# A change to a kernel

A Trainium2 kernel in raw Bass. Each change is traced through the code before it is run; then its result is given, and at the end why.

## The inputs

From the reference program:

~~~python
D_MODEL = 1024
BATCH = 1
SEQ = 512
DEPTH = 1
CHUNK = 64
N_META = 16
LN_EPS = 1e-5
RMS_EPS = 1e-6
HG_HEADS = 8
HG_DK = 128
HG_DV = D_MODEL // HG_HEADS
HG_K_WIDTH = HG_HEADS * HG_DK
HG_V_WIDTH = HG_HEADS * HG_DV
LRU_WIDTH = D_MODEL
LRU_BLOCKS = 8
LRU_BLOCK = LRU_WIDTH // LRU_BLOCKS
CONV_W = 4
LRU_C = 8.0
SPLIT_SIZES = (HG_K_WIDTH, HG_K_WIDTH, HG_V_WIDTH, HG_V_WIDTH, LRU_WIDTH, LRU_WIDTH, D_MODEL, D_MODEL)
IN_COLS = 2 * HG_K_WIDTH + 2 * HG_V_WIDTH + 2 * LRU_WIDTH + 2 * D_MODEL
N_EXPERTS = 64
TOP_K = 6
D_EXPERT = 256
D_SHARED = 256
ROUTED_SCALE = 2.5
EXPERT_BLOCK = 128
DEEPNORM_ALPHA = (2.0 * DEPTH) ** 0.25
DEEPNORM_BETA = (8.0 * DEPTH) ** -0.25
kernel_name = 'hybrid_hgrn2_rglru_moe_block'
~~~

The reference program's inputs, by name, type and shape:

~~~text
x: float32 [1, 512, 1024]
meta_tokens: float32 [16, 1024]
ln_in_g: float32 [1024]
ln_in_b: float32 [1024]
w_in: float32 [1, 1024, 8192]
b_in: float32 [1, 8192]
hg_lb_logits: float32 [2, 1024]
hg_norm_g: float32 [1, 128]
conv_w: float32 [1, 4, 1024]
conv_b: float32 [1, 1024]
lru_wa: float32 [1, 8, 128, 128]
lru_ba: float32 [1, 1024]
lru_wx: float32 [1, 8, 128, 128]
lru_bx: float32 [1, 1024]
lru_lambda: float32 [1, 1024]
w_out: float32 [1, 1024, 1024]
ln1_g: float32 [1, 1024]
ln1_b: float32 [1, 1024]
router_w: float32 [1, 1024, 64]
router_bias: float32 [1, 64]
we_gate: float32 [1, 64, 1024, 256]
we_up: float32 [1, 64, 1024, 256]
we_down: float32 [1, 64, 256, 1024]
ws_gate: float32 [1, 1024, 256]
ws_up: float32 [1, 1024, 256]
ws_down: float32 [1, 256, 1024]
ln2_g: float32 [1, 1024]
ln2_b: float32 [1, 1024]
~~~

## The kernel

This version passes the check below. Parts that the changes do not touch are left out, as marked.

~~~python
from contextlib import ExitStack
import numpy as np
import concourse.bass as bass
from concourse import mybir
P = 128
D = 1024
KB = D // P
META = 16
T = 512
TA = META + T
TT = T // P
HEADS = 8
GROUPS = 8
GQ, GF, GV, GO, GX, GL, GHG, GLRU = range(8)
W_ORDER = (GF, GQ, GV, GX, GO, GL, GHG, GLRU)
CHUNK = 64
SUB = 16
NSUB = CHUNK // SUB
NCH = T // CHUNK
# ... lines 20 to 24 left out
EXTRA = T * TOP_K // SLOTS
ITEMS = E + EXTRA
QUAD = 4
QUADS_MAX = ITEMS // QUAD
CHUNK_W = 2048
CHUNKS = 3
RAW = 6
FAR = 4096.0
ALPHA = 2.0 ** 0.25
# ... lines 34 to 42 stand in the diff
F32R = mybir.dt.float32r
BF16 = mybir.dt.bfloat16
I32 = mybir.dt.int32
AX = mybir.AxisListType.X
class Steps:
    def __init__(self, eng, sem, base=0):
        self.eng, self.sem, self.base, self.n = eng, sem, base, 0
    def __call__(self, ins):
        self.n += 1
        ins.then_inc(self.sem, 1)
        self.eng.wait_ge(self.sem, self.base + self.n)
    def add(self, ins):
        self.n += 1
        ins.then_inc(self.sem, 1)
    def sync(self):
        self.eng.wait_ge(self.sem, self.base + self.n)
def program(nc, a, out, stop=9, dbg=None):
    with ExitStack() as whole:
        sems = {}
        def sem(name):
            if name not in sems:
                sems[name] = whole.enter_context(nc.semaphore(name))
            return sems[name]
        top = [(nc.sbuf_base + 63) // 64 * 64]
        def sb(name, shape, dt=F32, at=None):
            size = int(np.prod(shape[1:])) * (2 if dt == BF16 else 4)
            if at is None:
                at = top[0]
                top[0] += (size + 63) // 64 * 64
                assert top[0] <= nc.sbuf_usable_end, (name, top[0])
            return nc.alloc_sbuf_tensor_at(name, shape, dt, offset=at)
# ... lines 74 to 81 left out
        mem["merged"] = sb("merged", [P, HEADS, T], at=raw_at + (RAW - 2) * CHUNK_W * 4)
# ... lines 83 to 90 left out
        mem["slot_of"] = sb("slot_of", [P, ITEMS + QUAD, TT])
# ... lines 92 to 106 left out
def front(nc, a, sem, sb, banks, mem, stop, dbg, top):
# ... lines 108 to 110 left out
    def sb_low(name, shape):
        at = low[0]
        low[0] += int(np.prod(shape[1:])) * 4
        assert low[0] <= top_low
        return sb(name, shape, at=at)
# ... lines 116 to 118 left out
    par = [sb(f"par{s}", [P, NCOL]) for s in range(2)]
# ... lines 120 to 124 left out
    def load_head(sp, j, s):
        for n in range(0, GROUPS, 2):
            sp.dma_start(w[s][:, n:n + 2], a["w_in"][j, :, n:n + 2]).then_inc(sem(f"w_here_{n // 2}_{s}"), 16)
            if n == 0:
                sp.dma_start(par[s][:], a["head_cols"][j]).then_inc(sem(f"par_here_{s}"), 16)
                sp.dma_start(vb[s][:], a["v_bias"][j]).then_inc(sem(f"par_here_{s}"), 16)
                sp.dma_start(lw[s][:], a["lru_w"][j]).then_inc(sem(f"lw_here_{s}"), 16)
    both = top[0]
    with nc.Block() as block:
# ... lines 134 to 156 left out
        def _(v):
# ... lines 158 to 166 left out
            for t in range(TT + 1):
                n = P if t < TT else META
                v.wait_ge(std_ready, t + 1)
                st(v.reciprocal(rs[0:n, t, 0:1], rs[0:n, t, 1:2]))
                v.tensor_scalar(xin[0:n, t], xin[0:n, t], mv[0:n, t, 0:1], rs[0:n, t, 0:1],
                                ALU.subtract, ALU.mult).then_inc(xn_ready, 1)
            v.wait_ge(consts, 64)
            for k in range(KB):
                v.wait_ge(tr_ready, k + 1)
                v.tensor_scalar(hT[:, k, META:TA], banks[k % 4][:, 0:T], cols[:, 0, k:k + 1],
# ... lines 177 to 182 left out
        def _(act):
            for t in range(TT + 1):
                n = P if t < TT else META
                act.wait_ge(var_ready, t + 1)
                act.activation(rs[0:n, t, 1:2], rs[0:n, t, 0:1], ACT.Sqrt).then_inc(std_ready, 1)
# ... lines 188 to 203 left out
            gst = Steps(pool, sem("pool_step"))
            pool.wait_ge(rows_here, 32)
            for t in range(TT):
                pool.wait_ge(xn_ready, t + 1)
                gst(pool.tensor_tensor(h_res[:, t], xin[:, t], g_row[:], ALU.mult))
                gst(pool.tensor_tensor(h_res[:, t], h_res[:, t], b_row[:], ALU.add))
    if stop <= 1:
        dump(nc, sem, dbg, hT[:, :, :])
# ... lines 212 to 218 stand in the diff
        b = sb_low("b", [P, TA])
        q = sb_low("q", [P, T])
        eq = sb_low("eq", [P, T])
        eb = sb_low("eb", [P, T])
        q_in = sb("q_in", [P, T])
        q_st = sb("q_st", [P, T])
        k_in = sb_low("k_in", [P, NSUB, NCH, CHUNK])
        k_st = sb("k_st", [P, TA])
# ... lines 227 to 231 left out
        S = sb_low("S", [P, NCH, P])
        o2 = sb("o2", [P, T])
        rms = sb("rms", [P, T])
        y = sb("y", [P, T])
        xr = sb("xr", [P, CONV_W - 1 + TA])
        xc = sb("xc", [P, TA])
        rr = sb("rr", [P, TA])
        ii = sb("ii", [P, TA])
        la = sb("la", [P, TA])
        pp = sb("pp", [P, TA])
        u = sb("u", [P, TA])
# ... lines 243 to 249 stand in the diff
        B5, B6 = banks[4], banks[5]
        halves = lambda t: t[:, :].rearrange("p (t h s) -> p t h s", t=TT, h=2)
        of_half = lambda bank: bank[:, 0:TT * CHUNK].rearrange("p (t s) -> p t s", t=TT)
        chunked = lambda t: t.rearrange("p (c s) -> p c s", c=NCH)
        per_head = ("f_done q_done v_done x_done o_done l_done hg_done lru_done kt_done ri_done sc_done "
                    "kv_done out_done rms_done").split()
# ... lines 256 to 261 stand in the diff
                    sp.wait_ge(sem("merged_done"), 2 * r + s - 1)
# ... lines 263 to 268 stand in the diff
                    def project(bank, g, meta_at=None, after=None):
                        n = W_ORDER.index(g)
                        pe.wait_ge(sem(f"w_here_{n // 2}_{s}"), 16 * r + 16)
                        for k in range(KB):
                            last = pe.matmul(bank[:, 0:T], w[s][:, n, k], hT[:, k, META:TA],
                                             start=(k == 0), stop=(k == KB - 1))
                        if meta_at is not None:
                            if after:
                                pe.wait_ge(sem(after), j + 1)
                            for k in range(KB):
# ... lines 279 to 290 stand in the diff
                        n = P if t < TT else META
                        if t == TT:
                            pe.wait_ge(sem("f_taken"), j + 1)
                        o = BV_[:, t * P:(t + 1) * P] if t < TT else B7[0:META, 128:256]
                        c0 = META + t * P if t < TT else 0
                        for k in range(KB):
# ... lines 297 to 303 stand in the diff
                    pe.wait_ge(sem("qk_ready"), j + 1)
                    for t in range(TT):
                        pe.transpose(B4[:, t * P:(t + 1) * P], k_st[:, META + t * P:META + (t + 1) * P], ident[:])
                    pe.wait_ge(sem("x_taken"), j + 1)
                    pe.transpose(B7[0:META, 256:384], k_st[:, 0:META], ident[:]).then_inc(pe_sem["kt_done"], 1)
                    pe.wait_ge(sem("q_taken"), j + 1)
                    project(BQ_, GL).then_inc(pe_sem["l_done"], 1)
                    pe.wait_ge(sem("xc_ready"), j + 1)
                    pe.wait_ge(sem(f"lw_here_{s}"), 16 * r + 16)
                    pe.wait_ge(sem("kt_taken"), j + 1)
                    for i, bank in enumerate((B5, B6)):
                        pe.matmul(bank[:, 0:T], lw[s][:, i], xc[:, META:TA], start=True, stop=True)
                        last = pe.matmul(B7[:, 32 + 16 * i:48 + 16 * i], lw[s][:, i], xc[:, 0:META],
                                         start=True, stop=True)
                    last.then_inc(pe_sem["ri_done"], 1)
                    pe.wait_ge(sem("kt_taken"), j + 1)
                    for c in range(NCH):
                        t, h0 = c // 2, CHUNK * (c % 2)
                        for i in range(NSUB):
                            last = pe.matmul(B4[h0:h0 + CHUNK, t * CHUNK + i * SUB:t * CHUNK + (i + 1) * SUB],
# ... lines 324 to 340 stand in the diff
                        t, h0 = c // 2, CHUNK * (c % 2)
                        o = (B4, B6)[c % 2][:, t * CHUNK:(t + 1) * CHUNK]
# ... lines 343 to 359 stand in the diff
                    act.wait_ge(pe_sem["q_done"], j + 1)
                    act.activation(eq[:], BQ_[:, 0:T], ACT.Sigmoid, bias=c(C_BQ)).then_inc(sem("sigq_ready"), 1)
                    act.wait_ge(sem("f_ready"), j + 1)
                    act.activation(u[:], f[:], ACT.Ln).then_inc(sem("lf_ready"), 1)
                    act.wait_ge(pe_sem["v_done"], j + 1)
                    act.activation(vm[:], B7[0:META, 128:256], ACT.Copy)
                    act.activation(vt[:].rearrange("p t c -> p (t c)"), BV_[:, 0:T], ACT.Copy).then_inc(sem("v_taken"), 1)
                    act.wait_ge(pe_sem["x_done"], j + 1)
                    act.activation(xr[:, 3:3 + META], B7[:, 16:16 + META], ACT.Identity, bias=c(C_BX))
                    act.activation(xr[:, 3 + META:3 + TA], BX_[:, 0:T], ACT.Identity, bias=c(C_BX)).then_inc(sem("x_taken"), 1)
                    act.wait_ge(sem("args_ready"), j + 1)
                    act.activation(eq[:], eq[:], ACT.Exp)
                    act.activation(eb[:], b[:, META:TA], ACT.Exp)
                    for i in range(NSUB):
                        n = SUB * (i + 1)
                        act.activation(k_in[:, i, :, 0:n], k_in[:, i, :, 0:n], ACT.Exp)
                    act.activation(k_st[:], k_st[:], ACT.Exp).then_inc(sem("exps_ready"), 1)
                    act.wait_ge(pe_sem["o_done"], j + 1)
                    act.activation(sg[0][:], BF_[:, 0:T], ACT.Sigmoid, bias=c(C_BG)).then_inc(sem("sigo_ready"), 1)
                    act.wait_ge(pe_sem["kt_done"], j + 1)
                    act.activation(kTm[:], B7[0:META, 256:384], ACT.Copy)
                    act.activation(kT[:].rearrange("p t c -> p (t c)"), B4[:, 0:T], ACT.Copy).then_inc(sem("kt_taken"), 1)
                    act.wait_ge(pe_sem["l_done"], j + 1)
                    act.activation(gx[:], BQ_[:, 0:T], ACT.Identity, bias=c(C_BL)).then_inc(sem("l_taken"), 1)
                    act.wait_ge(pe_sem["ri_done"], j + 1)
                    act.activation(rr[:, 0:META], B7[:, 32:48], ACT.Sigmoid, bias=c(C_BA))
# ... lines 386 to 433 stand in the diff
                    v.wait_ge(sem("lf_ready"), j + 1)
                    st(v.tensor_tensor_scan(b[:], reset[:], u[:], 0.0, ALU.mult, ALU.add))
                    b4 = b[:, META:TA].rearrange("p (c i s) -> p c i s", c=NCH, i=NSUB)
                    mid = b4[:, :, :, SUB // 2 - 1:SUB // 2]
                    v.wait_ge(sem("q_taken"), j + 1)
                    st.add(v.tensor_tensor(eq[:].rearrange("p (c i s) -> p (c i) s", c=NCH, i=NSUB),
                                           b4.rearrange("p c i s -> p (c i) s"),
                                           mid.rearrange("p c i s -> p (c i) s").broadcast_to([P, NCH * NSUB, SUB]),
                                           ALU.subtract))
                    bc = chunked(b[:, META:TA])
                    for i in range(NSUB):
                        n = SUB * (i + 1)
                        st.add(v.tensor_tensor(k_in[:, i, :, 0:n], mid[:, :, i].broadcast_to([P, NCH, n]),
                                               bc[:, :, 0:n], ALU.subtract))
                    st.add(v.tensor_tensor(chunked(k_st[:, META:TA]), bc[:, :, CHUNK - 1:CHUNK].broadcast_to([P, NCH, CHUNK]),
                                           bc, ALU.subtract))
                    st(v.tensor_tensor(k_st[:, 0:META], b[:, META - 1:META].broadcast_to([P, META]), b[:, 0:META],
                                       ALU.subtract))
                    v.sem_inc(sem("args_ready"), 1)
                    v.wait_ge(sem("x_taken"), j + 1)
                    st(v.tensor_scalar(xc[:], xr[:, 3:3 + TA], c(C_W3), c(C_CB), ALU.mult, ALU.add))
                    for i in range(3):
                        ins = v.scalar_tensor_tensor(xc[:], xr[:, i:i + TA], c(C_W0 + i), xc[:], ALU.mult, ALU.add)
                        if i < 2:
                            st(ins)
                        else:
                            ins.then_inc(sem("xc_ready"), 1)
                    v.wait_ge(sem("exps_ready"), j + 1)
                    st.add(v.tensor_tensor(q_in[:], q[:], eq[:], ALU.mult))
                    st.add(v.tensor_tensor(q_st[:], q[:], eb[:], ALU.mult))
                    kc = chunked(kk[:, META:TA])
                    for i in range(NSUB):
                        n = SUB * (i + 1)
                        st.add(v.tensor_tensor(k_in[:, i, :, 0:n], k_in[:, i, :, 0:n], kc[:, :, 0:n], ALU.mult))
                    st(v.tensor_tensor(k_st[:], k_st[:], kk[:], ALU.mult))
# ... lines 469 to 475 stand in the diff
                    v.wait_ge(pe_sem["sc_done"], j + 1)
                    v.tensor_tensor(sc[:], B4[:, 0:TT * CHUNK].rearrange("p (t c) -> p t c", t=TT),
                                    cmask[:].rearrange("p (a c) -> p a c", a=1).broadcast_to([P, TT, CHUNK]),
                                    ALU.mult).then_inc(sem("sc_ready"), 1)
                    v.wait_ge(pe_sem["kv_done"], j + 1)
                    st(v.tensor_copy(S[:, 0], B7[:, 384:512]))
                    for n in range(1, NCH):
                        ins = v.scalar_tensor_tensor(S[:, n], S[:, n - 1], eb[:, n * CHUNK - 1:n * CHUNK],
                                                     (B5, B6)[(n - 1) % 2][:, (n - 1) // 2 * P:((n - 1) // 2 + 1) * P], ALU.mult, ALU.add)
                        if n < NCH - 1:
# ... lines 486 to 527 stand in the diff
                    assert st.n == N, st.n
    if stop <= 2:
        dump(nc, sem, dbg, merged[:, :, :])
def load_chunk(sp, a, raw, sem, slot, expert, c):
    src = a["w_gate_up"][expert, :, c] if c < 2 else a["w_down"][expert]
    return sp.dma_start(raw[:, slot], src).then_inc(sem(f"raw_here_{slot}"), 16)
def out_and_route(nc, a, sem, sb, banks, pair, mem, stop, dbg):
    ident, ones, acc, merged, raw = (mem[n] for n in ("ident", "ones", "acc", "merged", "raw"))
    x_hi, x_lo = mem["x_hi"], mem["x_lo"]
    w_out = sb("w_out", [P, HEADS, D])
    g1 = sb("g1", [P, D])
    b1 = sb("b1", [P, D])
    h1T = sb("h1T", [P, KB, T])
# ... lines 541 to 544 left out
    aT = sb("aT", [P, 2, T])
# ... lines 546 to 548 left out
    before = sb("before", [P, P])
# ... lines 550 to 555 left out
    with nc.Block() as block:
# ... lines 557 to 574 left out
        def _(pe):
            for t in range(TT):
                if t >= 2:
                    pe.wait_ge(sem("mix_taken"), t - 1)
                for n in range(2):
                    if t == 0:
                        pe.wait_ge(for_out[n], 16)
                    for j in range(HEADS):
                        last = pe.matmul(banks[2 * (t % 2) + n][:, :], merged[:, j, t * P:(t + 1) * P],
                                         w_out[:, j, n * 512:(n + 1) * 512], start=(j == 0), stop=(j == HEADS - 1))
# ... lines 585 to 593 left out
        def _(v):
            st = Steps(v, sem("ln1_step"))
            v.wait_ge(sem("ln1_here"), 32)
            def normed(t):
                v.wait_ge(sem("std1_ready"), t + 1)
                st(v.reciprocal(rs[:, t, 0:1], rs[:, t, 1:2]))
                st(v.tensor_scalar(acc[:, t], acc[:, t], mv[:, t, 0:1], rs[:, t, 0:1], ALU.subtract, ALU.mult))
                st(v.tensor_tensor(acc[:, t], acc[:, t], g1[:], ALU.mult))
                v.tensor_tensor(acc[:, t], acc[:, t], b1[:], ALU.add).then_inc(sem("h1_ready"), 1)
            def part_lo(t):
                v.wait_ge(sem("x_hi_ready"), t + 1)
                v.tensor_tensor(x_lo[:, t], acc[:, t].rearrange("p (q k) -> p k q", k=KB), x_hi[:, t].bitcast(F32),
                                ALU.subtract)
# ... lines 607 to 620 left out
        def _(act):
            for t in range(TT):
                act.wait_ge(sem("var1_ready"), t + 1)
                act.activation(rs[:, t, 1:2], rs[:, t, 0:1], ACT.Sqrt).then_inc(sem("std1_ready"), 1)
# ... lines 625 to 649 left out
    with nc.Block() as block:
        R, PO, W_, SM = banks[0], banks[1], banks[6], banks[7]
# ... lines 652 to 708 left out
        def _(act):
            act.wait_ge(sem("logits_done"), 1)
            act.activation(sc[:].rearrange("p t e -> p (t e)"), R[:, 0:TT * E], ACT.Sigmoid).then_inc(sem("scores_ready"), 1)
# ... lines 712 to 717 left out
        def _(v):
# ... lines 719 to 740 left out
            st(v.reciprocal(norm[:, :, 1], norm[:, :, 0]))
# ... lines 742 to 756 left out
            st(v.tensor_scalar(d1[:], iota[:, 0:EXTRA], cnt[:, 2:3], None, ALU.subtract))
# ... lines 758 to 768 left out
            st.add(v.tensor_scalar(mem["slot_of"][:, 0:ITEMS].rearrange("p i t -> p t i"),
                                   R[:, 0:TT * ITEMS].rearrange("p (t i) -> p t i", t=TT), FAR, None, ALU.subtract))
            w3 = mem["weight_of"][:].rearrange("p i t n -> p t i n")
            left = [W_[:, 0:TT * ITEMS].rearrange("p (t i) -> p t i", t=TT), left1[:], left2[:]]
            for n in range(3):
                st(v.tensor_copy(w3[:, :, :, n], left[n]))
                if n < 2:
                    st(v.tensor_tensor(left[n + 1], left[n], w3[:, :, :, n], ALU.subtract))
# ... lines 777 to 780 left out
            st(v.tensor_scalar(q2[:, 14:15], q2[:, 13:14], float(E // QUAD), None, ALU.add))
# ... lines 782 to 784 left out
def experts(nc, a, sem, sb, banks, pair, mem, stop, dbg):
# ... lines 786 to 788 left out
    xg = sb("xg", [P, QUAD, KB, 2, SLOTS], F32R)
# ... lines 790 to 793 left out
    Sr = sb("Sr", [P, TT, QUAD, SLOTS], F32R)
    Sb = sb("Sb", [P, TT, QUAD, 2, SLOTS], BF16)
    ST = [sb(f"ST{n}", [P, TT, P], F32R) for n in range(QUAD)]
    wcol = sb("wcol", [P, QUAD])
    y = [sb(f"y{n}", [P, D], F32R) for n in range(QUAD)]
# ... lines 799 to 803 left out
    def quads(eng):
        return eng.value_load(mem["quads"][0:1, 0:1], min_val=E // QUAD, max_val=QUADS_MAX)
    with nc.Block() as block:
        @block.sync
        def _(sp):
# ... lines 809 to 816 left out
            for i in range(2, QUAD):
                load(i, i, i)
            n_quads = quads(sp)
            with sp.Fori(1, n_quads) as q:
                for u in range(QUAD):
                    e = sp.value_load(mem["expert_of"][0:1, bass.ds(QUAD * q + u, 1)], min_val=0, max_val=E - 1)
                    load(QUAD * q + u, u, e)
            for c in range(2):
                sp.wait_ge(sem(f"raw_here_{c}"), 32 * n_quads)
                sp.sem_inc(sem(f"raw_here_{c}"), 16)
        @block.tensor
        def _(pe):
# ... lines 829 to 850 left out
                    last.then_inc(sem("gate_up_half"), 1)
            def turn(i):
                pe.wait_ge(sem("gu_ready"), i + 1)
                for m in range(4):
                    last = pe.matmul(TR[:, m * SLOTS:(m + 1) * SLOTS], gu[:, m * P:(m + 1) * P], two[:],
                                     start=True, stop=True)
                last.then_inc(sem("tr_done"), 1)
            def down(i, u):
# ... lines 859 to 865 stand in the diff
                            last = pe.matmul(Y[u % 2][:, n * 512:(n + 1) * 512], flat(a_in[:, j, pa]),
                                             split[2][:, pw, j * D + n * 512:j * D + (n + 1) * 512],
                                             start=(j == 0 and m == 0), stop=(j == 1 and m == 2))
                last.then_inc(sem("y_done"), 1)
            def scatter(q, g0, g1):
                for g in range(g0, g1):
                    t, n = g // 2, g % 2
                    pe.wait_ge(sem("sum_free"), 2 * TT * q + g + 1)
                    for u in range(QUAD):
                        last = pe.matmul(SUM[g % 2][:, :], ST[u][:, t], y[u][:, n * 512:(n + 1) * 512],
                                         start=(u == 0), stop=(u == QUAD - 1))
                    last.then_inc(sem("sum_done"), 1)
            def slots_turned(q):
                pe.wait_ge(sem("S_built"), q + 1)
                pe.wait_ge(sem("sum_free"), 2 * TT * q + 2 * TT + 2)
                for u in range(QUAD):
                    for t in range(TT):
                        at = (u % 2) * 512 + t * P
                        pe.transpose(XG[u // 2].bitcast(BF16)[:, at:at + P], flat(Sb[:, t, u]), ident_b[:])
                        last = pe.matmul(WC[:, (u * TT + t) * 3:(u * TT + t) * 3 + 3], flat(Sb[:, t, u]),
# ... lines 886 to 902 stand in the diff
                gate_up(i + 1, 1)
                slots_turned(q)
# ... lines 905 to 920 stand in the diff
            eng.wait_ge(sem(f"raw_here_{n % RAW}"), 16 * (2 * q + n // RAW) + 16)
            return raw[:, n % RAW]
        def xg_out(k):
            return xg[:, :, k].rearrange("p u a s -> p a u s")
        def xg_in(k):
            return XG[k % 2].rearrange("p (a u s) -> p a u s", a=2, u=QUAD)
        @block.scalar
        def _(act):
            def split_hi(q, u, c):
# ... lines 930 to 936 stand in the diff
                    act.wait_ge(sem("x_done"), KB * r + k + 1)
                    act.activation(xg_out(k), xg_in(k), ACT.Copy).then_inc(sem("xg_act"), 1)
            for c in range(2):
                split_hi(0, 0, c)
            take_x(0)
            with act.Fori(0, quads(act)) as q:
                for u in range(QUAD):
                    i = QUAD * q + u
                    act.wait_ge(sem("gate_up_half"), 2 * i + 1)
                    split_hi(q, u + 1, 0)
                    act.wait_ge(sem("gate_up_half"), 2 * i + 2)
                    act.activation(gu[:], GU[:, :], ACT.Copy).then_inc(sem("gu_ready"), 1)
                    split_hi(q, u + 1, 1)
                    if u == 1:
                        act.wait_ge(sem("st_done"), q + 1)
                        for m in range(2):
# ... lines 953 to 959 stand in the diff
                    act.wait_ge(sem("tr_done"), i + 1)
                    act.activation(flat(act_s[:]), TR[:, 0:2 * SLOTS], ACT.Silu).then_inc(sem("silu2_ready"), 1)
                take_x(q + 1)
                y_first(q, QUAD * q + QUAD - 1, QUAD - 1)
        def split_lo(eng, q, u, c, cols, name):
            eng.wait_ge(sem(f"hi{c}_ready"), QUAD * q + u + 1)
            n = CHUNKS * u + c
            eng.tensor_tensor(split[c][:, 1, cols], raw[:, n % RAW, cols], split[c][:, 0, cols].bitcast(F32),
                              ALU.subtract).then_inc(sem(name), 1)
        @block.vector
        def _(v):
            def build(r):
                at = slot_of[:, bass.ds(QUAD * r, QUAD)].rearrange("p u t -> p t u")\
                    .rearrange("p t (u s) -> p t u s", s=1)
                row = iota[:].rearrange("p (t u s) -> p t u s", t=1, u=1)
                v.tensor_tensor(Sr[:], row.broadcast_to([P, TT, QUAD, SLOTS]), at.broadcast_to([P, TT, QUAD, SLOTS]),
# ... lines 976 to 982 left out
            def y_second(i, u):
                v.wait_ge(sem("y_hi_ready"), i + 1)
                v.scalar_tensor_tensor(y[u][SLOTS:P], Y[u % 2][SLOTS:P, :], wcol[SLOTS:P, u:u + 1],
                                       y[u][SLOTS:P].bitcast(F32), ALU.mult, ALU.subtract).then_inc(sem("y_ready"), 1)
# ... lines 987 to 993 left out
            v.sem_inc(sem("sum_free"), 2)
# ... lines 995 to 997 left out
            n_quads = quads(v)
            with v.Fori(0, n_quads) as q:
                for u in range(QUAD):
                    i = QUAD * q + u
# ... lines 1002 to 1007 left out
                    if u == 1:
                        v.wait_ge(sem("st_done"), q + 1)
                        v.tensor_reduce(wcol[:], WC[:, 0:QUAD * TT * 3].rearrange("p (u n) -> p u n", u=QUAD), AX,
                                        ALU.add).then_inc(sem("wcol_ready"), 1)
                        for m in range(2):
                            ins = v.tensor_copy(ST[2 + m][:].rearrange("p t c -> p (t c)"),
                                                XG[1].bitcast(BF16)[:, m * 512:(m + 1) * 512])
                        ins.then_inc(sem("ST_dve"), 1)
# ... lines 1016 to 1024 left out
                    v.tensor_tensor(a_in[:, :, 1], twice, a_in[:, :, 0].bitcast(F32), ALU.subtract)\
# ... lines 1026 to 1029 left out
                y_second(QUAD * q + QUAD - 1, QUAD - 1)
            add_up(n_quads, 0, 8)
        @block.gpsimd
        def _(pool):
            def lo(q, u, c):
                split_lo(pool, q, u, c, slice(LD, CHUNK_W), f"lo{c}_pool")
            def copies(r):
                for m in range(2):
                    ins = pool.tensor_copy(Sb[:, :, :, m], Sr[:].bitcast(F32))
                ins.then_inc(sem("S_built"), 1)
            pool.wait_ge(sem("S_half"), 1)
            copies(0)
            for c in range(2):
                lo(0, 0, c)
# ... lines 1044 to 1050 stand in the diff
                    lo(q, u + 1, 1)
                    if u == 2:
                        pool.wait_ge(sem("S_half"), q + 2)
                        pool.wait_ge(sem("st_done"), q + 1)
                    lo(q, u, 2)
                    if u == 2:
                        copies(q + 1)
def output_norm(nc, a, sem, sb, mem, out):
# ... lines 1059 to 1064 left out
    with nc.Block() as block:
# ... lines 1066 to 1074 left out
        def _(act):
            for t in range(TT):
                act.wait_ge(sem("var2_ready"), t + 1)
                act.activation(rs[:, t, 1:2], rs[:, t, 0:1], ACT.Sqrt).then_inc(sem("std2_ready"), 1)
        @block.vector
        def _(v):
# ... lines 1081 to 1087 left out
            for t in range(TT):
# ... lines 1089 to 1091 left out
                st(v.reciprocal(rs[:, t, 0:1], rs[:, t, 1:2]))
                st(v.tensor_scalar(acc[:, t], acc[:, t], mv[:, t, 0:1], rs[:, t, 0:1], ALU.subtract, ALU.mult))
# ... lines 1094 to 1101 left out
            sp.wait_ge(sem("dumped"), 16)
def layout(i):
    w = {}
    w["x"] = i["x"][0]
    w["meta"] = i["meta_tokens"]
    w["w_in"] = i["w_in"][0].reshape(P, KB, GROUPS, HEADS, P).transpose(3, 0, 2, 1, 4)[:, :, list(W_ORDER)]
    b = i["b_in"][0].reshape(GROUPS, HEADS, P)
    lb = i["hg_lb_logits"].reshape(2, HEADS, P)
# ... lines 1110 to 1117 stand in the diff
    w["norm_rows"] = np.stack([i["ln_in_g"], i["ln_in_b"], i["ln1_g"][0], i["ln1_b"][0], i["ln2_g"][0], i["ln2_b"][0]])
    w["ident"] = np.eye(P, dtype=np.float32)
    s, t = np.arange(P)[:, None] % CHUNK, np.arange(CHUNK)[None]
    w["cmask"] = (s <= t).astype(np.float32)
    r = np.ones((P, TA), np.float32)
    r[:, 0] = 0
    r[:, META::CHUNK] = 0
    w["reset"] = r
    w["w_out"] = i["w_out"][0].reshape(HEADS, P, D).transpose(1, 0, 2)
    w["router_w"] = i["router_w"][0].reshape(P, KB, E)
    w["router_bias"] = i["router_bias"]
    w["ws_gate_up"] = np.concatenate([i["ws_gate"][0], i["ws_up"][0]], axis=1).reshape(P, KB, 2 * F)
    w["ws_down"] = i["ws_down"][0].reshape(2, P, D).transpose(1, 0, 2)
    w["w_gate_up"] = np.concatenate([i["we_gate"][0], i["we_up"][0]], axis=2).reshape(E, P, 2, CHUNK_W)
    w["w_down"] = i["we_down"][0].reshape(E, 2, P, D).transpose(0, 2, 1, 3).reshape(E, P, CHUNK_W)
    n = np.arange(P)
    w["before"] = (n[:, None] < n[None]).astype(np.float32)
    w["before2"] = w["before"] * (n[:, None] // E == n[None] // E).astype(np.float32)
    w["onehot"] = np.concatenate([np.tile(np.eye(E, dtype=np.float32), (2, 1)), np.zeros((P, EXTRA), np.float32)], axis=1)
    w["two"] = np.tile(np.eye(SLOTS, dtype=np.float32), (2, 1))
    w["iota"] = np.broadcast_to(np.arange(SLOTS, dtype=np.float32), (P, SLOTS))
    w["e_col"] = (n % E).astype(np.float32).reshape(P, 1)
    w["steps64"] = np.broadcast_to(np.arange(1, 13, dtype=np.float32) * SLOTS, (P, 12))
    w["steps4"] = np.broadcast_to(np.arange(12, dtype=np.float32) * QUAD, (P, 12))
    return {k: np.ascontiguousarray(v) for k, v in w.items()}
def kernel(**inputs):
    import concourse.bacc as bacc
    from concourse.bass_utils import run_bass_kernel_spmd
    arrays = {f"in_{n}": v for n, v in layout({n: np.asarray(v) for n, v in inputs.items()}).items()}
# ... lines 1147 to 1149 left out
    out = nc.dram_tensor("out", (T, D), F32, kind="ExternalOutput").ap()
    program(nc, aps, out)
    result = run_bass_kernel_spmd(nc, [arrays], core_ids=[0])
    return result.results[0]["out"].reshape(1, T, D)
~~~

## The check

Each version is built for the chip and then run in the instruction-level simulator with its race detector on. The run must end, and the outputs must be finite and agree with the reference within bounds. A version can fail by a data race, a semaphore race, a deadlock, NaN or inf, wrong values, a read of memory that it has not written, or a refusal by the build. The simulator fills memory that was never written with NaN and refuses most reads of bytes that still belong to an earlier tile.

## Change 1, to the kernel above

~~~diff
--- before.py
+++ after.py
@@ -34,9 +34,9 @@
 LN_EPS, RMS_EPS = 1e-5, 1e-6
 ROUTED_SCALE = 2.5
 GELU_A, GELU_B = 0.044715, 2.0 * 0.7978845608028654
-(C_BQ, C_BF, C_BG, C_BX, C_BL, C_BHG, C_BLRU, C_L0, C_L1, C_NG, C_W0, C_W1, C_W2, C_W3, C_CB,
- C_BA, C_BI, C_LAM) = range(18)
-NCOL = 18
+(C_BQ, C_BF, C_BG, C_BX, C_BL, C_BHG, C_BLRU, C_NG, C_W0, C_W1, C_W2, C_W3, C_CB, C_BA,
+ C_BI) = range(15)
+NCOL = 15
 ALU = mybir.AluOpType
 ACT = mybir.ActivationFunctionType
 F32 = mybir.dt.float32
@@ -212,7 +212,10 @@
         return
     top[0] = both
     with nc.Block() as block:
-        lb = sb("lb", [P, 4])
+        all_cols = sb("all_cols", [P, 3, HEADS])
+        lam = sb("lam", [P, 6, HEADS])
+        derived = sb("derived", [P, HEADS, 4])
+        own = [sb(f"own{s}", [P, 4]) for s in range(2)]
         sig_f = sb_low("sig_f", [P, TA])
         f = sb_low("f", [P, TA])
         kk = sb_low("kk", [P, TA])
@@ -243,7 +246,6 @@
         gx = sb("gx", [P, T])
         gt = sb("gt", [P, T])
         sg = [sb(f"sg{i}", [P, T]) for i in range(3)]
-        lam = sb("lam", [P, 8])
         eps = sb("eps", [P, 1])
         BF_, BQ_, BV_, BX_ = banks[0], banks[1], banks[2], banks[3]
         B4, B7 = banks[6], banks[7]
@@ -256,6 +258,7 @@
         pe_sem = {n: sem("pe_" + n) for n in per_head}
         @block.sync
         def _(sp):
+            sp.dma_start(all_cols[:], a["all_cols"]).then_inc(sem("all_cols_here"), 16)
             load_head(sp, 1, 1)
             with sp.Fori(1, HEADS // 2) as r:
                 for s in range(2):
@@ -263,6 +266,8 @@
                     load_head(sp, 2 * r + s, s)
         @block.tensor
         def _(pe):
+            for name in ("o_taken", "ri_taken", "l_taken", "hg_taken", "lru_taken"):
+                pe.sem_inc(sem(name), 1)
             with pe.Fori(0, HEADS // 2) as r:
                 for s in range(2):
                     j = 2 * r + s
@@ -279,12 +284,12 @@
                                 last = pe.matmul(B7[:, meta_at:meta_at + META], w[s][:, n, k],
                                                  hT[:, k, 0:META], start=(k == 0), stop=(k == KB - 1))
                         return last
-                    pe.wait_ge(sem("o_taken"), j)
-                    pe.wait_ge(sem("ri_taken"), j)
+                    pe.wait_ge(sem("o_taken"), j + 1)
+                    pe.wait_ge(sem("ri_taken"), j + 1)
                     project(BF_, GF, 0).then_inc(pe_sem["f_done"], 1)
-                    pe.wait_ge(sem("l_taken"), j)
+                    pe.wait_ge(sem("l_taken"), j + 1)
                     project(BQ_, GQ).then_inc(pe_sem["q_done"], 1)
-                    pe.wait_ge(sem("hg_taken"), j)
+                    pe.wait_ge(sem("hg_taken"), j + 1)
                     pe.wait_ge(sem(f"w_here_{W_ORDER.index(GV) // 2}_{s}"), 16 * r + 16)
                     pe.wait_ge(sem(f"par_here_{s}"), 32 * r + 32)
                     for t in range(TT + 1):
@@ -297,7 +302,7 @@
                             pe.matmul(o, hT[:, k, c0:c0 + n], w[s][:, W_ORDER.index(GV), k], start=(k == 0), stop=False)
                         last = pe.matmul(o, ones[0:1, 0:n], vb[s][:], start=False, stop=True)
                     last.then_inc(pe_sem["v_done"], 1)
-                    pe.wait_ge(sem("lru_taken"), j)
+                    pe.wait_ge(sem("lru_taken"), j + 1)
                     project(BX_, GX, 16, "v_taken").then_inc(pe_sem["x_done"], 1)
                     pe.wait_ge(sem("f_taken"), j + 1)
                     project(BF_, GO).then_inc(pe_sem["o_done"], 1)
@@ -324,17 +329,15 @@
                                              k_in[:, i, c], q_in[:, c * CHUNK + i * SUB:c * CHUNK + (i + 1) * SUB],
                                              start=True, stop=True)
                     last.then_inc(pe_sem["sc_done"], 1)
-                    pe.wait_ge(sem("v_taken"), j + 1)
-                    project(BV_, GHG).then_inc(pe_sem["hg_done"], 1)
-                    pe.wait_ge(sem("ri_taken"), j + 1)
+                    pe.wait_ge(sem("ri_taken"), j + 2)
                     pe.matmul(B7[:, 384:512], kTm[:], vm[:], start=True, stop=True)
                     for c in range(NCH - 1):
                         t, h0 = c // 2, CHUNK * (c % 2)
                         last = pe.matmul((B5, B6)[c % 2][:, t * P:(t + 1) * P], kT[h0:h0 + CHUNK, t],
                                          vt[h0:h0 + CHUNK, t], start=True, stop=True)
                     last.then_inc(pe_sem["kv_done"], 1)
-                    pe.wait_ge(sem("x_taken"), j + 1)
-                    project(BX_, GLRU).then_inc(pe_sem["lru_done"], 1)
+                    pe.wait_ge(sem("v_taken"), j + 1)
+                    project(BV_, GHG).then_inc(pe_sem["hg_done"], 1)
                     pe.wait_ge(sem("sc_ready"), j + 1)
                     pe.wait_ge(sem("S_ready"), j + 1)
                     for c in range(NCH):
@@ -343,17 +346,20 @@
                         pe.matmul(o, vt[h0:h0 + CHUNK, t], sc[h0:h0 + CHUNK, t], start=True, stop=False)
                         last = pe.matmul(o, S[:, c], q_st[:, c * CHUNK:(c + 1) * CHUNK], start=False, stop=True)
                     last.then_inc(pe_sem["out_done"], 1)
+                    pe.wait_ge(sem("x_taken"), j + 1)
+                    project(BX_, GLRU).then_inc(pe_sem["lru_done"], 1)
                     pe.wait_ge(sem("o2_ready"), j + 1)
                     pe.matmul(B5[:, 0:T], ones[:], o2[:], start=True, stop=True).then_inc(pe_sem["rms_done"], 1)
         @block.scalar
         def _(act):
             act.wait_ge(sem("eps_ready"), 1)
+            act.wait_ge(sem("lam_ready"), 1)
+            act.activation(lam[:, 1], lam[:, 0], ACT.Exp)
+            act.activation(derived[:, :, 0], derived[:, :, 1], ACT.Sigmoid).then_inc(sem("elam_ready"), 1)
             with act.Fori(0, HEADS // 2) as r:
                 for s in range(2):
                     j = 2 * r + s
                     c = lambda n: par[s][:, n:n + 1]
-                    act.wait_ge(sem("lbd_ready"), j + 1)
-                    act.activation(lb[:, 1:2], lb[:, 0:1], ACT.Sigmoid).then_inc(sem("lb_ready"), 1)
                     act.wait_ge(pe_sem["f_done"], j + 1)
                     act.activation(sig_f[:, 0:META], B7[:, 0:META], ACT.Sigmoid, bias=c(C_BF))
                     act.activation(sig_f[:, META:TA], BF_[:, 0:T], ACT.Sigmoid, bias=c(C_BF)).then_inc(sem("f_taken"), 1)
@@ -386,48 +392,59 @@
                     act.activation(rr[:, META:TA], B5[:, 0:T], ACT.Sigmoid, bias=c(C_BA))
                     act.activation(ii[:, 0:META], B7[:, 48:64], ACT.Sigmoid, bias=c(C_BI))
                     act.activation(ii[:, META:TA], B6[:, 0:T], ACT.Sigmoid, bias=c(C_BI)).then_inc(sem("ri_taken"), 1)
+                    act.wait_ge(sem("ri_taken"), j + 2)
                     act.wait_ge(sem("gelu_arg"), j + 1)
                     act.activation(gt[:], gt[:], ACT.Sigmoid, scale=GELU_B).then_inc(sem("gelu_sig"), 1)
+                    act.activation(la[:], rr[:], ACT.Exp, scale=own[s][:, 2:3])
+                    act.activation(pp[:], rr[:], ACT.Tanh, scale=own[s][:, 3:4]).then_inc(sem("a_ready"), 1)
                     act.wait_ge(pe_sem["hg_done"], j + 1)
                     act.activation(sg[1][:], BV_[:, 0:T], ACT.Sigmoid, bias=c(C_BHG)).then_inc(sem("hg_taken"), 1)
-                    act.wait_ge(pe_sem["lru_done"], j + 1)
-                    act.activation(sg[2][:], BX_[:, 0:T], ACT.Sigmoid, bias=c(C_BLRU)).then_inc(sem("lru_taken"), 1)
-                    act.wait_ge(sem("lam_ready"), j + 1)
-                    act.activation(lam[:, 1:2], lam[:, 0:1], ACT.Exp).then_inc(sem("elam_ready"), 1)
-                    act.wait_ge(sem("c8_ready"), j + 1)
-                    act.wait_ge(sem("ri_taken"), j + 1)
-                    act.activation(la[:], rr[:], ACT.Exp, scale=lam[:, 3:4]).then_inc(sem("a_ready"), 1)
-                    act.activation(pp[:], rr[:], ACT.Tanh, scale=lam[:, 4:5]).then_inc(sem("a_ready"), 1)
-                    act.wait_ge(sem("u2_ready"), j + 1)
-                    act.activation(pp[:], pp[:], ACT.Sqrt, scale=2.0).then_inc(sem("u_root"), 1)
                     act.wait_ge(pe_sem["out_done"], j + 1)
                     act.activation(halves(o2)[:, :, 0], of_half(B4), ACT.Square)
                     act.activation(halves(o2)[:, :, 1], of_half(B6), ACT.Square).then_inc(sem("o2_ready"), 1)
+                    act.wait_ge(pe_sem["lru_done"], j + 1)
+                    act.activation(sg[2][:], BX_[:, 0:T], ACT.Sigmoid, bias=c(C_BLRU)).then_inc(sem("lru_taken"), 1)
+                    act.wait_ge(sem("u2_ready"), j + 1)
+                    act.activation(pp[:], pp[:], ACT.Sqrt, scale=2.0).then_inc(sem("u_root"), 1)
                     act.wait_ge(pe_sem["rms_done"], j + 1)
                     act.activation(rms[:], B5[:, 0:T], ACT.Sqrt, bias=eps[:], scale=1.0 / P).then_inc(sem("rms_ready"), 1)
         @block.vector
         def _(v):
-            N = 64
+            N = 42
             st0 = Steps(v, sem("dve2_step"))
             st0.add(v.memset(k_in[:], 0.0))
             st0.add(v.memset(xr[:, 0:3], 0.0))
             v.memset(eps[:], RMS_EPS).then_inc(sem("eps_ready"), 1)
-            st0.sync()
+            v.wait_ge(sem("all_cols_here"), 16)
+            st0(v.tensor_scalar(lam[:, 5], all_cols[:, 0], -1.0, None, ALU.mult))
+            st0.add(v.tensor_scalar(lam[:, 2], lam[:, 5], 0.0, None, ALU.max))
+            st0.add(v.tensor_tensor(derived[:, :, 1], all_cols[:, 1], all_cols[:, 2], ALU.subtract))
+            st0(v.tensor_tensor(lam[:, 0], lam[:, 5], all_cols[:, 0], ALU.min))
+            v.sem_inc(sem("lam_ready"), 1)
+            v.wait_ge(sem("elam_ready"), 1)
+            e_, t_, s2, ac = lam[:, 1], lam[:, 3], lam[:, 4], lam[:, 5]
+            st0.add(v.tensor_scalar(derived[:, :, 1], derived[:, :, 0], -1.0, 1.0, ALU.mult, ALU.add))
+            st0(v.tensor_scalar(t_, e_, 2.0, None, ALU.add))
+            st0(v.reciprocal(t_, t_))
+            st0(v.tensor_tensor(t_, t_, e_, ALU.mult))
+            st0(v.tensor_tensor(s2, t_, t_, ALU.mult))
+            st0(v.tensor_scalar(ac, s2, 2.0 / 15, 2.0 / 13, ALU.mult, ALU.add))
+            for n in (11, 9, 7, 5, 3, 1):
+                st0(v.tensor_tensor(ac, ac, s2, ALU.mult))
+                st0(v.tensor_scalar(ac, ac, 2.0 / n, None, ALU.add))
+            st0(v.tensor_tensor(ac, ac, t_, ALU.mult))
+            st0(v.tensor_tensor(ac, ac, lam[:, 2], ALU.add))
+            st0.add(v.tensor_scalar(derived[:, :, 2], ac, -8.0, None, ALU.mult))
+            st0(v.tensor_scalar(derived[:, :, 3], ac, 8.0, None, ALU.mult))
             with v.Fori(0, HEADS // 2) as r:
                 for s in range(2):
                     j = 2 * r + s
                     st = Steps(v, sem("dve2_step"), N * j + st0.n)
                     c = lambda n: par[s][:, n:n + 1]
                     v.wait_ge(sem(f"par_here_{s}"), 32 * r + 32)
-                    v.tensor_tensor(lb[:, 0:1], c(C_L0), c(C_L1), ALU.subtract).then_inc(sem("lbd_ready"), 1)
-                    st(v.tensor_scalar(lam[:, 5:6], c(C_LAM), -1.0, None, ALU.mult))
-                    st.add(v.tensor_scalar(lam[:, 2:3], lam[:, 5:6], 0.0, None, ALU.max))
-                    v.tensor_tensor(lam[:, 0:1], lam[:, 5:6], c(C_LAM), ALU.min).then_inc(sem("lam_ready"), 1)
-                    v.wait_ge(sem("lb_ready"), j + 1)
-                    st.add(v.tensor_scalar(lb[:, 2:3], lb[:, 1:2], -1.0, 1.0, ALU.mult, ALU.add))
+                    st(v.tensor_copy(own[s][:], derived[:, bass.ds(j, 1)].rearrange("p a n -> p (a n)")))
                     v.wait_ge(sem("f_taken"), j + 1)
-                    st.sync()
-                    st(v.tensor_scalar(f[:], sig_f[:], lb[:, 2:3], lb[:, 1:2], ALU.mult, ALU.add))
+                    st(v.tensor_scalar(f[:], sig_f[:], own[s][:, 1:2], own[s][:, 0:1], ALU.mult, ALU.add))
                     v.tensor_scalar(kk[:], f[:], -1.0, 1.0, ALU.mult, ALU.add).then_inc(sem("f_ready"), 1)
                     v.wait_ge(sem("sigq_ready"), j + 1)
                     v.scalar_tensor_tensor(q[:], BQ_[:, 0:T], c(C_BQ), eq[:], ALU.add, ALU.mult).then_inc(sem("q_taken"), 1)
@@ -469,7 +486,7 @@
                     v.sem_inc(sem("qk_ready"), 1)
                     v.wait_ge(sem("sigo_ready"), j + 1)
                     v.scalar_tensor_tensor(sg[0][:], BF_[:, 0:T], c(C_BG), sg[0][:], ALU.add, ALU.mult).then_inc(sem("o_taken"), 1)
-                    v.wait_ge(sem("l_taken"), j + 1)
+                    v.wait_ge(sem("l_taken"), j + 2)
                     st(v.tensor_tensor(gt[:], gx[:], gx[:], ALU.mult))
                     st(v.tensor_scalar(gt[:], gt[:], GELU_A, 1.0, ALU.mult, ALU.add))
                     v.tensor_tensor(gt[:], gt[:], gx[:], ALU.mult).then_inc(sem("gelu_arg"), 1)
@@ -486,42 +503,28 @@
                             st(ins)
                         else:
                             ins.then_inc(sem("S_ready"), 1)
-                    v.wait_ge(sem("elam_ready"), j + 1)
-                    e_, t_, s2, ac = lam[:, 1:2], lam[:, 5:6], lam[:, 6:7], lam[:, 7:8]
-                    st(v.tensor_scalar(t_, e_, 2.0, None, ALU.add))
-                    st(v.reciprocal(t_, t_))
-                    st(v.tensor_tensor(t_, t_, e_, ALU.mult))
-                    st(v.tensor_tensor(s2, t_, t_, ALU.mult))
-                    st(v.tensor_scalar(ac, s2, 2.0 / 15, 2.0 / 13, ALU.mult, ALU.add))
-                    for n in (11, 9, 7, 5, 3, 1):
-                        st(v.tensor_tensor(ac, ac, s2, ALU.mult))
-                        st(v.tensor_scalar(ac, ac, 2.0 / n, None, ALU.add))
-                    st(v.scalar_tensor_tensor(ac, ac, t_, lam[:, 2:3], ALU.mult, ALU.add))
-                    st.add(v.tensor_scalar(lam[:, 3:4], ac, -8.0, None, ALU.mult))
-                    st(v.tensor_scalar(lam[:, 4:5], ac, 8.0, None, ALU.mult))
-                    v.sem_inc(sem("c8_ready"), 1)
-                    v.wait_ge(sem("ri_taken"), j + 1)
-                    v.wait_ge(sem("a_ready"), 2 * j + 2)
+                    v.wait_ge(sem("ri_taken"), j + 2)
+                    v.wait_ge(sem("a_ready"), j + 1)
                     st.add(v.tensor_tensor(ii[:], ii[:], xc[:], ALU.mult))
                     st(v.tensor_scalar(u[:], pp[:], 1.0, None, ALU.add))
                     st(v.reciprocal(u[:], u[:]))
                     v.tensor_tensor(pp[:], pp[:], u[:], ALU.mult).then_inc(sem("u2_ready"), 1)
+                    v.wait_ge(sem("gelu_sig"), j + 1)
+                    st(v.tensor_tensor(gx[:], gx[:], gt[:], ALU.mult))
                     v.wait_ge(sem("u_root"), j + 1)
                     st(v.tensor_tensor(u[:], pp[:], ii[:], ALU.mult))
                     st(v.tensor_tensor_scan(pp[:], la[:], u[:], 0.0, ALU.mult, ALU.add))
-                    v.wait_ge(sem("gelu_sig"), j + 1)
-                    st(v.tensor_tensor(gx[:], gx[:], gt[:], ALU.mult))
                     st(v.tensor_tensor(gx[:], gx[:], pp[:, META:TA], ALU.mult))
-                    v.wait_ge(sem("lru_taken"), j + 1)
+                    v.wait_ge(sem("lru_taken"), j + 2)
                     st(v.tensor_tensor(gx[:], gx[:], sg[2][:], ALU.mult))
                     v.wait_ge(sem("rms_ready"), j + 1)
                     st(v.reciprocal(y[:], rms[:]))
                     for h, bank in enumerate((B4, B6)):
                         st(v.scalar_tensor_tensor(halves(y)[:, :, h], of_half(bank), c(C_NG), halves(y)[:, :, h],
                                                   ALU.mult, ALU.mult))
-                    v.wait_ge(sem("o_taken"), j + 1)
+                    v.wait_ge(sem("o_taken"), j + 2)
                     st(v.tensor_tensor(y[:], y[:], sg[0][:], ALU.mult))
-                    v.wait_ge(sem("hg_taken"), j + 1)
+                    v.wait_ge(sem("hg_taken"), j + 2)
                     st(v.tensor_tensor(y[:], y[:], sg[1][:], ALU.mult))
                     v.tensor_tensor(merged[:, bass.ds(j, 1), :].rearrange("p a t -> p (a t)"), y[:], gx[:],
                                     ALU.add).then_inc(sem("merged_done"), 1)
@@ -859,7 +862,7 @@
                 pe.wait_ge(sem("a_in_ready"), i + 1)
                 split_here(i, 2)
                 if u >= 2:
-                    pe.wait_ge(sem("y_ready"), i - 1)
+                    pe.wait_ge(sem("y_ready"), i)
                 for n in range(2):
                     for j in range(2):
                         for m, (pa, pw) in enumerate(((0, 0), (0, 1), (1, 0))):
@@ -886,17 +889,18 @@
                                          weight_of[:, bass.ds(QUAD * q + u, 1), t], start=True, stop=True)
                 last.then_inc(sem("st_done"), 1)
             pe.wait_ge(sem("two_here"), 16)
+            for name in ("y_done", "ST_act", "ST_dve"):
+                pe.sem_inc(sem(name), 1)
             gather(0)
-            pe.wait_ge(sem("zeros_ready"), 1)
             n_quads = quads(pe)
             with pe.Fori(0, n_quads) as q:
                 i = QUAD * q
                 pe.wait_ge(sem("xg_act"), 4 * q + 4)
                 pe.wait_ge(sem("xg_dve"), 4 * q + 4)
                 gate_up(i, 0)
-                pe.wait_ge(sem("y_ready"), QUAD * q)
-                pe.wait_ge(sem("ST_act"), q)
-                pe.wait_ge(sem("ST_dve"), q)
+                pe.wait_ge(sem("y_ready"), QUAD * q + 1)
+                pe.wait_ge(sem("ST_act"), q + 1)
+                pe.wait_ge(sem("ST_dve"), q + 1)
                 scatter(q, 0, 4)
                 turn(i)
                 scatter(q, 4, 8)
@@ -905,16 +909,16 @@
                 down(i, 0)
                 turn(i + 1)
                 gate_up(i + 2, 2)
-                pe.wait_ge(sem("ST_dve"), q + 1)
+                pe.wait_ge(sem("ST_dve"), q + 2)
                 down(i + 1, 1)
                 turn(i + 2)
                 gate_up(i + 3, 3)
                 down(i + 2, 2)
                 turn(i + 3)
-                pe.wait_ge(sem("ST_act"), q + 1)
+                pe.wait_ge(sem("ST_act"), q + 2)
                 gather(q + 1)
                 down(i + 3, 3)
-            pe.wait_ge(sem("y_ready"), QUAD * n_quads)
+            pe.wait_ge(sem("y_ready"), QUAD * n_quads + 1)
             scatter(n_quads, 0, 8)
         def here(eng, q, u, c):
             n = CHUNKS * u + c
@@ -930,7 +934,7 @@
                 act.activation(split[c][:, 0], here(act, q, u, c), ACT.Copy).then_inc(sem(f"hi{c}_ready"), 1)
             def y_first(q, i, u):
                 act.wait_ge(sem("wcol_ready"), q + 1)
-                act.wait_ge(sem("y_done"), i + 1)
+                act.wait_ge(sem("y_done"), i + 2)
                 act.activation(y[u][:], Y[u % 2][:, :], ACT.Copy, scale=wcol[:, u:u + 1]).then_inc(sem("y_hi_ready"), 1)
             def take_x(r):
                 for k in range(0, KB, 2):
@@ -953,7 +957,7 @@
                             ins = act.activation(ST[m][:].rearrange("p t c -> p (t c)"),
                                                  XG[0].bitcast(BF16)[:, m * 512:(m + 1) * 512], ACT.Copy)
                         ins.then_inc(sem("ST_act"), 1)
-                    act.wait_ge(sem("y_done"), i)
+                    act.wait_ge(sem("y_done"), i + 1)
                     split_hi(q, u, 2)
                     if u:
                         y_first(q, i - 1, u - 1)
@@ -1044,7 +1048,7 @@
             for n in range(QUAD):
                 pool.memset(y[n][:].bitcast(F32), 0.0)
                 ins = pool.memset(ST[n][:].bitcast(F32), 0.0)
-            ins.then_inc(sem("zeros_ready"), 1)
+            ins.then_inc(sem("y_ready"), 1)
             with pool.Fori(0, quads(pool)) as q:
                 for u in range(QUAD):
                     lo(q, u + 1, 0)
@@ -1110,8 +1114,9 @@
     ng = np.broadcast_to(i["hg_norm_g"].reshape(1, P), (HEADS, P))
     cw = i["conv_w"][0].reshape(CONV_W, HEADS, P)
     h = lambda n: i[n][0].reshape(HEADS, P)
-    w["head_cols"] = np.stack([b[GQ], b[GF], b[GO], b[GX], b[GL], b[GHG], b[GLRU], lb[0], lb[1], ng, cw[0], cw[1],
-                               cw[2], cw[3], h("conv_b"), h("lru_ba"), h("lru_bx"), h("lru_lambda")], axis=2)
+    w["head_cols"] = np.stack([b[GQ], b[GF], b[GO], b[GX], b[GL], b[GHG], b[GLRU], ng, cw[0], cw[1],
+                               cw[2], cw[3], h("conv_b"), h("lru_ba"), h("lru_bx")], axis=2)
+    w["all_cols"] = np.stack([h("lru_lambda"), lb[0], lb[1]], axis=0).transpose(2, 0, 1)
     w["v_bias"] = b[GV].reshape(HEADS, 1, P)
     w["lru_w"] = np.stack([i["lru_wa"][0], i["lru_wx"][0]], axis=2)
     w["norm_cols"] = np.stack([i["ln_in_g"].reshape(P, KB), i["ln_in_b"].reshape(P, KB)], axis=1)
~~~

### Trace

1. Hunks in order.
 - Column names: three dropped, `NCOL` 18 to 15.
 - Block buffers: `lb` and the old `lam` replaced by `all_cols`, `lam`, `derived`, `own0/1`.
 - SP: one DMA into `all_cols`, semaphore `all_cols_here`.
 - PE front: five `sem_inc` of 1 on `o_taken`, `ri_taken`, `l_taken`, `hg_taken`, `lru_taken`; waits raised by one; GHG projection moved after the kv matmuls, GLRU after the out matmuls.
 - ACT front: `Exp` and lower-bound `Sigmoid` hoisted; order after `ri_taken` changed; `a_ready` once per head.
 - DVE front: lambda arithmetic hoisted, `N` 64 to 42, `gelu_sig` product moved earlier, waits raised.
 - Experts: `y_done`, `ST_act`, `ST_dve` start at 1 from PE; `zeros_ready` becomes an increment of `y_ready`; waits raised.
 - `layout`: `head_cols` loses three columns, `all_cols` added.

2. Parameter columns. The new stack holds seven biases, `ng`, four `cw`, `conv_b`, `lru_ba`, `lru_bx`: 7+1+4+3 = 15, in the order of the new names (C_NG=7, C_W0=8, C_CB=12, C_BA=13, C_BI=14). `par[s]` is `[P, 15]`, matching `head_cols[j]`. `all_cols` is stacked [3, 8, 128] and transposed (2, 0, 1) to [128, 3, 8], matching its SBUF tile. Row 0 is lambda, rows 1 and 2 the two logits.

3. Space. The four new shapes take 96, 192, 128 and 2×16 bytes, padded to 128+192+128+128 = 576; `lb` and old `lam` gave back 128. Each `par` pads to 64 rather than 128. Growth is a few hundred bytes and the total cannot be formed from the printed lines.

4. Hoisted arithmetic. `lam[:, 5]` = -λ is waited. `lam[:, 2]` = max(-λ, 0), `derived[:, :, 1]` = lb0-lb1 and `lam[:, 0]` = min(-λ, λ) are all covered by the following `st0(...)`, which waits for the whole count. Only then comes `v.sem_inc(sem("lam_ready"), 1)`. ACT makes `lam[:, 1]` = exp and `derived[:, :, 0]` = sigmoid, then raises `elam_ready`. ScalarE is strict FIFO by the Trainium skill's PSUM notes, and the increment sits on the second activation.
 Does DVE overwrite `derived[:, :, 1]` under ACT's read? It waits `elam_ready` first. Does `ac` = `lam[:, 5]` destroy a live value? Its two readers finished before `lam_ready`. The series ends with `ac * t_`, then `+ lam[:, 2]`, the two halves of the removed fused operation, and then -8 and +8. Slots 0 to 3 are lb, 1-lb, -8c, 8c. The users take 1 and 0 for `f`, 2 for `la`, 3 for `pp`; all agree. Every byte read has a prior writer.

5. `own[s]`. DVE copies `derived[:, bass.ds(j, 1)]`, shape [P,1,4] flattened to [P,4], the kind of dynamic slice `merged` uses. Does ACT read it too early? Copy is waited, then `f`, then `kk` raises `f_ready`, which ACT waits before `Ln`, well ahead of `la`. Is it overwritten at j+2 while ACT reads head j? DVE waits `a_ready` ≥ j+1 in head j, and that increment sits on the later of the two readers. Closed. The DVE readers of `own` are DVE itself, after a waited copy.

6. The step count. Per head: own 1, `f` 2, scan 3, `eq` 4, four `k_in` 8, `k_st` twice 10, `xc` 11, two more 13, `q_in` and `q_st` 15, four `k_in` 19, `k_st` 20, `gt` twice 22, `S[0]` 23, n=1..6 29, `ii` 30, `u` 31, reciprocal 32, `gx*gt` 33, `u` 34, scan 35, `gx*pp` 36, `gx*sg2` 37, `y` 38, halves 40, `sg0` 41, `sg1` 42. This equals `N = 42`. The base is `N * j + st0.n`, and the last `st0` call waited for everything, so the first head starts exactly there.

7. Biased semaphores in front. For j=0 PE waits ≥1, met by its own increment; for j=1 it waits 2, which is that plus head 0's; for j=7 it waits 8. The consumers in head j want head j's increment: count 1 + (j+1) = j+2, as written on `l_taken`, `ri_taken` (PE, ACT, DVE), `lru_taken`, `o_taken` and `hg_taken`. All printed waits on these five names are converted.
 Can another increment meet a wait instead? ACT's first `ri_taken` needs `ri_done`, DVE's first `o_taken` needs `o_done`, and those matmuls lie behind PE's sequencer increments in its stream. Thus PE's +1 always comes first, and each further +1 comes from one engine in order.

8. PE reorder and banks. kv writes B7[384:512], B5, B6 after `ri_taken` ≥ j+2, with ACT's reads of B5, B6 and B7 finished. GHG writes banks[2] after `v_taken`, while DVE reads B4 to B7 for scores and S: other banks. out writes B4 and B6 after `sc_ready` and `S_ready`; the final S step is preceded by waited steps, so B6 is free. GLRU writes banks[3] after `x_taken`, while ACT squares B4/B6. rms writes B5 after `o2_ready`, with B5 last read for S.
 Next head: BF needs `o_taken` and `ri_taken`; B7's `S[0]` read is behind `S_ready`, already waited. BV needs `hg_taken`, BX `lru_taken`. B4 is next written after `qk_ready` of j+1, which DVE raises after finishing head j's reads. B5/B6 wait `xc_ready` likewise, and DVE had waited `rms_ready`. No bank meets two engines.

9. Does the new order deadlock? ACT: `ri_taken`, `gelu_arg`, `a_ready`, `hg_done`, `out_done`, `lru_done`, `u2_ready`, `rms_done`. DVE raises `gelu_arg` after `l_taken`, then needs `sc_done`, `kv_done`; PE reaches kv once `ri_taken` arrives. After kv, `hg_done` needs only `v_taken` and its own weights. `out_done` needs `S_ready`, which DVE raises before asking for `a_ready`. `u2_ready` needs `a_ready`, already raised. `u_root` comes after `o2_ready` and `lru_done`, neither of which waits on later DVE work. rms follows `o2_ready`. No cycle.

10. Reused buffers. `la` and `pp` of j+1 are written after `gelu_arg` of j+1, which follows DVE's reads of head j. The single `a_ready` covers `la` by ACT's FIFO. `gx` for j+1 needs `l_done`, behind `qk_ready` of j+1. `sg[1]`, `sg[2]` come after that too. `o2` is rewritten after ACT waited `rms_done`. Moving `gx*gt` keeps `gelu_sig` ahead of it, and a waited step precedes `gx*pp`. `w[s]` reload waits `merged_done`, which lies beyond the moved GLRU reading it.

11. Experts. Pool's final memset raises `y_ready` to 1; PE at q=0 waits 1 before `scatter`. Can DVE's `y_second` supply that 1? It needs `y_hi_ready`, hence `y_done` of `down(0)`, which follows that scatter. `gather(0)` and `gate_up` do not read `y` or `ST`. For i=2 `down` waits 2 = zeros + y(0); i=3 waits 3; q=1 waits 5 = 1+4; the end waits 4n+1. `y_done`: ACT waits i+1 for i earlier downs and (i-1)+2 = i+1 in `y_first`. `ST_act`/`ST_dve`: q+1 at the top, q+2 after this quad's copies. All shift by exactly one. DVE lines 1002-1007 and 1016-1024 are left out, so a direct wait there on `y_done` cannot be checked.

12. Weighing. Legality, counts, ordering and values all close. The riskiest new access is ACT's read of `own[s]` against DVE's rewrite, closed by `v.wait_ge(sem("a_ready"), j + 1)`; next is `y_ready` with two incrementing engines, closed by PE's wait before `scatter`. The forecast is a pass, with the small remainder in unseen DVE lines.

Verdict before the run: it passes the check (chance of passing: 90 in 100).

### Result

The version failed with a data race.

~~~text
RaceCondition: Single-core race (core 0)
READ(par1_58) without proper synchronization with prior op WRITE(par1_58) that updates par_here_1 to 16, but this READ only waited on par_here_1 >= 0. The prior op is SDMA packets on HWDGE queue of SP (qSPDynamicHW) engines 0,1,2,3,4,5,6,7,8,9,10,11,12,13,14,15 (#20 on engine 0).
Prior Instruction I-319 :  SP DMACopy out=[dt.float32@par1_58_set:[[15, 128], [1, 15]]] in=[dt.float32@in_head_cols_set+1920:[[15, 128], [1, 15]]] queue=qSPDynamicHW mode=Copy oob_is_err=True cce_op=AluOpType.bypass single_packet=False ant_dge_precooked=True  update:S[par_here_1]+=16
Current Instruction I-933 : ACT Activation wait:S[pe_f_done]>=R[Activation_tmp_914] out=[dt.float32@sig_f_282_set:[[528, 128], [1, 16]]] in=[dt.float32@pair3_set+512:[[1024, 128], [1, 16]], dt.float32@par1_58_set+1:[[15, 128], [1, 1]], 1, 0] func=ActivationFunctionType.Sigmoid 
~~~

## Trying a fix

The ACT `Sigmoid` into `sig_f` reads column 1 of `par[1]`, `c(C_BF)`, without being ordered after SP's DMA of `head_cols` into it. That DMA updates `par_here_1` to 16; the read carries only `par_here_1` >= 0. Before the change ACT waited `lb_ready`, whose chain ran through `lbd_ready` and DVE's wait for `32 * r + 32`. Hoisting the lower bound removed both semaphores. What remains is `f_done`: PE has then waited for the weights only, since its own `par_here` wait comes later, before the GV matmuls. ACT needs the wait at its first reader, for both `s`; 32 counts the `par` and `v_bias` DMAs. Later column readers follow it on ACT; DVE keeps its wait, and PE waits for `vb` and `lw`.

~~~diff
--- before.py
+++ after.py
@@ -361,4 +361,5 @@
                     j = 2 * r + s
                     c = lambda n: par[s][:, n:n + 1]
+                    act.wait_ge(sem(f"par_here_{s}"), 32 * r + 32)
                     act.wait_ge(pe_sem["f_done"], j + 1)
                     act.activation(sig_f[:, 0:META], B7[:, 0:META], ACT.Sigmoid, bias=c(C_BF))
~~~

The wait uses DVE's own threshold and covers every ACT read of that head's columns. A reload waits `merged_done`, which follows ACT's last column read through `lru_taken`, so no later DMA increment can stand in for a counted one. No step count or space changes, and SP's load needs nothing from ACT's current head, so no cycle arises. The remaining risk is a second fault in the expert block, where DVE lines are left out. Chance of passing: 88 in 100.

The patched version passed the check.

The run confirms that the added wait closes the reported race; it was not run on a chip. The patch cures the fault and keeps every hoist. Its threshold also makes ACT wait for `v_bias`, which ACT does not read, because both DMAs raise `par_here_{s}`. PE's `par_here` wait, moved above `project(BF_, GF, 0)`, would be another place, but would hold the matmuls too. Two slips in the cause: ACT waited `act.wait_ge(sem("lbd_ready"), j + 1)` and raised `lb_ready`; and PE waited for `o_taken` and `ri_taken`, not weights only.

## Why change 1 failed

A tile filled by DMA may be read only once the reading engine knows that DMA complete, here by its completion semaphore, awaited directly or through a chain. DVE's subtract of `c(C_L0)` and `c(C_L1)`, placed after its own wait, carried that to ACT before the change. A chip could read a stale or partly landed bias: the Trainium skill's DMA page says only the completion semaphore orders a transfer, not the queue. Not run there.

The trace in hindsight. No step visited `par[s]` as read by ACT. Step 2 checked its shape and columns only. Step 4 followed the tiles of the hoisted arithmetic and step 5 followed `own[s]`, but neither took up the `bias=c(C_BF)` reads. Step 12 is therefore false where it says that "ordering" closes.

The removed `lbd_ready` and `lb_ready` lines were never listed with what they carried; step 1 names only the hoist. The printed code showed it: `load_head` fills `par` by a DMA of its own that raises `par_here_{s}` and is issued after the weights' DMA, so the wait on the weights' semaphore ahead of GF cannot stand in for it.

The recount of 42 in step 6 holds. The patched version's pass does not contradict step 11's account of the biased counts.

To carry over. When a handshake between two engines is deleted, list every wait the producer had made before it, for a DMA or for another engine, and check that each access of the consumer that relied on one still has a wait of its own or another chain to it.
